# A change to a kernel

A Trainium2 kernel in raw Bass. Each change is traced through the code before it is run; then its result is given, and at the end why.

## The inputs

From the reference program:

~~~python
D_MODEL = 1024
BATCH = 1
SEQ = 256
DEPTH = 2
CHUNK = 64
N_META = 16
Q_BLOCK = 128
N_A = DEPTH // 2
N_B = DEPTH - N_A
ALPHA = (2.0 * DEPTH) ** 0.25
BETA = (8.0 * DEPTH) ** -0.25
CONV_W = 31
N_HEADS = 8
HEAD_DIM = D_MODEL // N_HEADS // 2
V_DIM = 2 * HEAD_DIM
ROT_DIM = HEAD_DIM // 4
ROPE_THETA = 500000.0
N_GROUPS = 4
EXPERTS_PER_GROUP = 4
N_EXPERTS = N_GROUPS * EXPERTS_PER_GROUP
TOP_K = 2
D_EXPERT = D_MODEL // 2
EPS = 1e-5
kernel_name = "yoco_conformer_diffattn_hmoe_trunk"
_drawn_inputs = setup_inputs
def setup_inputs(seed: int = 0) -> dict:
    key = jax.random.key(seed)
    ks = jax.random.split(key, 32)
    f32 = jnp.float32
    def nrm(k, shape, scale):
        return jax.random.normal(k, shape, f32) * scale
    d = D_MODEL
    qkw = N_HEADS * 2 * HEAD_DIM
    vw = N_HEADS * V_DIM
    return {
        "x": nrm(ks[0], (BATCH, SEQ, d), 1.0),
        "meta_tokens": nrm(ks[1], (N_META, d), 1.0),
        "conv_w_pw1": nrm(ks[2], (N_A, d, 2 * d), d ** -0.5),
        "conv_b_pw1": nrm(ks[3], (N_A, 2 * d), 0.01),
        "conv_w_dw": nrm(ks[4], (N_A, CONV_W, d), CONV_W ** -0.5),
        "conv_b_dw": nrm(ks[5], (N_A, d), 0.01),
        "conv_ln_g": 1.0 + nrm(ks[6], (N_A, d), 0.02),
        "conv_ln_b": nrm(ks[7], (N_A, d), 0.01),
        "conv_w_pw2": nrm(ks[8], (N_A, d, d), BETA * d ** -0.5),
        "conv_b_pw2": nrm(ks[9], (N_A, d), 0.01),
        "kv_w_k": nrm(ks[10], (d, qkw), d ** -0.5),
        "kv_w_v": nrm(ks[11], (d, vw), BETA * d ** -0.5),
        "attn_w_q": nrm(ks[12], (N_B, d, qkw), d ** -0.5),
        "attn_lam_q1": nrm(ks[13], (N_B, HEAD_DIM), 0.1),
        "attn_lam_k1": nrm(ks[14], (N_B, HEAD_DIM), 0.1),
        "attn_lam_q2": nrm(ks[15], (N_B, HEAD_DIM), 0.1),
        "attn_lam_k2": nrm(ks[16], (N_B, HEAD_DIM), 0.1),
        "attn_subln_g": 1.0 + nrm(ks[17], (N_B, V_DIM), 0.02),
        "attn_w_o": nrm(ks[18], (N_B, vw, d), BETA * vw ** -0.5),
        "post_ln_g": 1.0 + nrm(ks[19], (DEPTH, 2, d), 0.02),
        "post_ln_b": nrm(ks[20], (DEPTH, 2, d), 0.01),
        "moe_w_group": nrm(ks[21], (DEPTH, d, N_GROUPS), d ** -0.5),
        "moe_b_group": nrm(ks[22], (DEPTH, N_GROUPS), 0.01),
        "moe_w_expert": nrm(ks[23], (DEPTH, d, N_EXPERTS), d ** -0.5),
        "moe_b_expert": nrm(ks[24], (DEPTH, N_EXPERTS), 0.01),
        "moe_w1": nrm(ks[25], (DEPTH, N_EXPERTS, d, D_EXPERT), d ** -0.5),
        "moe_w3": nrm(ks[26], (DEPTH, N_EXPERTS, d, D_EXPERT), d ** -0.5),
        "moe_w2": nrm(ks[27], (DEPTH, N_EXPERTS, D_EXPERT, d), BETA * D_EXPERT ** -0.5),
    }
def setup_inputs(seed=0):
    import zlib
    import numpy as np
    out = dict(_drawn_inputs(seed))
    spreads = {}
    factors = {'conv_b_pw1': 7.674,
     'conv_b_dw': 6.997,
     'conv_ln_g': 4.821,
     'conv_ln_b': 8.0,
     'conv_b_pw2': 4.125,
     'attn_lam_q1': 3.794,
     'attn_lam_k1': 5.185,
     'attn_lam_q2': 3.748,
     'attn_lam_k2': 4.821,
     'attn_subln_g': 64.912,
     'moe_b_group': 6.059,
     'moe_b_expert': 107.837}
    for name, (base, spread) in spreads.items():
        noise = np.random.default_rng([zlib.crc32(name.encode()), seed]).standard_normal(out[name].shape)
        drawn = base * np.exp(spread * noise) if base else spread * noise
        out[name] = __import__('jax').numpy.asarray(drawn.astype(out[name].dtype))
    for name, factor in factors.items():
        out[name] = (out[name] * factor).astype(out[name].dtype)
    return out
~~~

## The kernel

This version passes the check below. Parts that the changes do not touch are left out, as marked.

~~~python
import math
from contextlib import ExitStack
import numpy as np
import concourse.bass as bass
from concourse import mybir
F32 = mybir.dt.float32
I32 = mybir.dt.int32
U32 = mybir.dt.uint32
ALU = mybir.AluOpType
ACT = mybir.ActivationFunctionType
AX = mybir.AxisListType.X
P = 128
D = 1024
NC_ = D // P
SEQ = 256
META = 16
T0 = SEQ + META
CHUNK = 64
TAPS = 31
PAD = TAPS - 1
HEADS = 8
HEAD_DIM = 64
ROT = HEAD_DIM // 4
GROUPS = 4
PER_GROUP = 4
EXPERTS = GROUPS * PER_GROUP
DE = 512
DEPTH = 2
ALPHA = (2.0 * DEPTH) ** 0.25
EPS = 1e-5
LAM_INIT = 0.8 - 0.6 * math.exp(-0.3 * 1)
THETA = 500000.0
SLOTS = 32
MAX_ITEMS = (2 * T0 + EXPERTS * (SLOTS - 1)) // SLOTS
MIN_ITEMS = 2 * SEQ // SLOTS
WRITTEN = MIN_ITEMS - P // SLOTS
TILES = [(T0 + P - 1) // P, SEQ // P]
TOKENS = [T0, SEQ]
QUARTERS = 4
BRICK = 4096
RING = 9
AHEAD = RING // 3
FIXED = [AHEAD, 0]
GROUPS_OF_TURNS = (EXPERTS + 2) // 3
ORDER = 3 * GROUPS_OF_TURNS + 1
LIVE_GROUPS = ORDER + EXPERTS
BIG = 3.0e38
DVE_CHUNKS = 5
ROWS = 32
ROUNDS = (TAPS + 3) // 4
PIECES = NC_ // 2
DIAGS = (NC_ - DVE_CHUNKS) * TAPS
CONV_BANKS = ((4, 5, 6, 7), (0, 1, 2, 3), (4, 5, 6, 7))
SUM_BANK = (4, 0, 5)
MEAN_BANK = (1, 4, 4)
FULL = len(range(0, T0, SLOTS))
CONST_AT = {}
def make_constants():
    parts, at = [], 0
    def put(name, a):
        nonlocal at
        a = np.broadcast_to(np.asarray(a, np.float32), (P, np.asarray(a).shape[-1]))
        CONST_AT[name] = (at, at + a.shape[1])
        parts.append(a)
        at += a.shape[1]
    put("ident", np.eye(P))
    put("before", np.triu(np.ones((P, P)), 1))
    put("ones", np.ones((1, P)))
    put("mean_d", np.full((1, P), 1.0 / D))
    put("fold", np.tile(np.eye(ROWS), (P // ROWS, 1)))
    put("slot", np.arange(SLOTS)[None])
    put("neg4", np.arange(4)[None] - 16.0)
    put("full", [list(range(0, T0, SLOTS))])
    put("minus_e", -np.arange(EXPERTS)[None])
    put("expert", np.arange(EXPERTS)[None])
    put("turn0", np.arange(ORDER)[None] - FIXED[0])
    put("turn1", np.arange(ORDER)[None] - FIXED[1])
    put("scaled_ident", np.eye(P) * ALPHA)
    t = np.arange(3)[None] * P + np.arange(P)[:, None]
    put("valid", (t < T0).astype(np.float32))
    put("far", np.tile((t >= T0) * 1.0e6, (1, 2)))
    put("eps", [[EPS]])
    half = ROT // 2
    inv = np.float32(THETA) ** (-np.arange(0, ROT, 2, dtype=np.float32) / np.float32(ROT))
    ang = np.arange(T0, dtype=np.float32)[None] * inv.astype(np.float32)[:, None]
    cos, sin = np.ones((P, T0), np.float32), np.zeros((P, T0), np.float32)
    for base in (0, HEAD_DIM):
        for k in range(half):
            cos[base + k] = cos[base + half + k] = np.cos(ang[k])
            sin[base + k] = -np.sin(ang[k])
            sin[base + half + k] = np.sin(ang[k])
    CONST_AT["late"] = (at, None)
    put("cos", cos)
    put("sin", sin)
    for i in range(2):
        q = META + i * P + np.arange(P)
        keys = np.arange(KEYS[i])
        cid = lambda p: np.where(p < META, 0, 1 + (p - META) // CHUNK)
        put(f"mask{i}", np.where(cid(keys)[None] <= cid(q)[:, None], 0.0, -BIG))
    return np.ascontiguousarray(np.concatenate(parts, axis=1), dtype=np.float32)
KEYS = [META + P, T0]
CONSTS = make_constants()
VEC_AT = {"b_pw1": 0, "b_dw": 16, "ln_g": 24, "ln_b": 32, "b_pw2": 40, "post_g": 48, "post_b": 80, "subln": 112}
VEC_ROWS = 113
SWAP = [k + 8 if k < 8 else k - 8 if k < 16 else k for k in range(32)]
def trunk(nc, a, out):
    with ExitStack() as ctx:
        def sb(name, shape, dt=F32):
            return ctx.enter_context(nc.sbuf_tensor(name, shape, dt))
        sems = {}
        def sem(name):
            if name not in sems:
                sems[name] = ctx.enter_context(nc.semaphore(name))
            return sems[name]
        ring = sb("ring", [P, RING, BRICK])
        const = sb("const", [P, CONSTS.shape[1]])
        vec = sb("vec", [P, VEC_ROWS])
        wdw = sb("wdw", [P, TAPS * NC_])
        wr = sb("wr", [P, 2, NC_, 20])
        br = sb("br", [1, 2, 20])
        lamv = sb("lamv", [P, 4, HEAD_DIM])
        tok = sb("tok", [P, 3, D])
        xT = sb("xT", [P, NC_, T0])
        work = sb("work", [P, 7104])
        small = sb("small", [P, 736])
        tab = sb("tab", [1, 2, LIVE_GROUPS + 1], I32)
        biggest_i = sb("biggest_i", [1, 1], I32)
        qswp = sb("qswp", [P, SEQ])
        pos_i = sb("pos_i", [P, 2, 6], I32)
        ps = ctx.enter_context(nc.psum_tensor("ps", [P, 8, 512], F32))
        ybuf = [nc.dram_tensor(f"ybuf{l}", (MAX_ITEMS * SLOTS, D), F32, kind="Internal").ap() for l in range(2)]
        def cst(name):
            lo, hi = CONST_AT[name]
            return const[:, lo:hi]
        ident = cst("ident")
        def view(lo, *dims, rows=P):
            n = int(np.prod(dims))
            v = work[0:rows, lo:lo + n]
            if len(dims) == 2:
                v = v.rearrange("p (a b) -> p a b", b=dims[1])
            return v
        def scores_of(i):
            if i == 0:
                return ps[:, 0, :].rearrange("p (c k) -> p c k", c=2)[:, :, 0:KEYS[0]]
            return ps[:, 2:4, 0:KEYS[1]]
        def m_bank(c):
            return (0, 1, 2, 3, 6, 7, 0, 1)[c]
        def diag(i):
            return tok[:, :, :].rearrange("p j d -> p (j d)")[:, i * ROWS:(i + 1) * ROWS]
        glu = view(0, NC_, PAD + T0)
        cv = view(2416, NC_, T0)
        sq = view(4592, NC_, T0)
        sig = view(4592, 2, T0)
        partial = [[view(5136, 2, T0), view(5680, 2, T0)], [view(6224, 2, T0), sig]]
        vrow = view(5200, 3, P)
        xg, hs = view(0, 256), view(256, 256)
        ysb = view(1440, 2, 256)
        xTg = view(768, NC_, SLOTS)
        hT = view(1024, 4, SLOTS)
        pick = view(1152, 3, SLOTS)
        peq = view(1248, 6, SLOTS)
        wdiag = view(2048, 4, P)
        late_eq, late_pick = view(1440, 6, SLOTS), view(1632, 3, SLOTS)
        late_pickT = view(6656, 3 * P, rows=SLOTS)
        y_late = view(0, D, rows=SLOTS)
        stacked = work[0:80, 7040:7056]
        def sum_bank(j, half):
            return ((6, 7), (5, 2), (0, 3))[j][half]
        rows_of = [[view(2560, 2, D), view(4608, 2, D)],
                   [view(2560, 2, D), xT[:, :, :].rearrange("p c t -> p (c t)")[:, 0:2 * D].rearrange("p (a b) -> p a b", b=D)]]
        lnrow = view(4608, 2, D)
        def z_rows(j):
            return rows_of[0][j][:, 0, :] if j < 2 else rows_of[0][0][:, 1, :]
        kT = view(0, HEADS, T0)
        qT = view(2176, HEADS, SEQ)
        otok = qT
        oT = view(0, HEADS, SEQ)
        raw = view(4224, 2, T0)
        swp = view(4768, T0)
        qz = view(4224, 4, SEQ)
        prob = view(5248, 2, 2 * T0)
        pdT = view(6336, 2, 3 * P)
        vtok = tok
        rstd = view(0, T0)
        std = view(T0, T0)
        o_ = 0
        def sm(n, *dims):
            nonlocal o_
            v = small[:, o_:o_ + n]
            o_ += n
            if len(dims) == 2:
                v = v.rearrange("p (a b) -> p a b", b=dims[1])
            if len(dims) == 3:
                v = v.rearrange("p (a b c) -> p a b c", b=dims[1], c=dims[2])
            return v
        lg = sm(60, 3, 20)
        gmax, gsum, gw, sel = sm(3), sm(3), sm(3), sm(3)
        geq, gex, cand, gone = sm(12, 3, 4), sm(12, 3, 4), sm(12, 3, 4), sm(12, 3, 4)
        el, oh1, oh2, el2 = sm(12, 3, 4), sm(12, 3, 4), sm(12, 3, 4), sm(12, 3, 4)
        m1, m2, e2, wsum = sm(3), sm(3), sm(3), sm(3)
        wts = sm(6, 2, 3)
        AA = sm(96, 2, 3, 16)
        Asum = sm(48, 3, 16)
        rk, bs, pos = sm(6), sm(6), sm(6)
        nit, table, ebase = sm(16), sm(LIVE_GROUPS + 1), sm(16)
        key, srt, srt2, turn_of = sm(16), sm(16), sm(16), sm(16)
        osum, orms = sm(16), sm(16)
        live16, live, live2 = sm(16), sm(1), sm(1)
        bn, mv, tstd, trs, centre = sm(12), sm(6, 3, 2), sm(3), sm(3), sm(3)
        lam2, lame, nlam, subg = sm(2), sm(2), sm(1), sm(1)
        mx, den, rden, r2 = sm(4, 2, 2), sm(4, 2, 2), sm(4, 2, 2), sm(2)
        alpha_b = sm(8)
        big, bige = sm(1), sm(16)
        begun, groups6 = sm(1), sm(GROUPS_OF_TURNS)
        assert o_ <= 736
        lgT = view(544, 3 * P)
        PROD, PROD2, PROD3, PROD4 = 990, 1300, 1600, 1900
        def prod4(lo, dims):
            v = work[:, lo:lo + int(np.prod(dims))]
            return v.rearrange("p (a b c) -> p a b c", b=dims[1], c=dims[2])
        def V(name, k):
            return vec[:, VEC_AT[name] + k:VEC_AT[name] + k + 1]
        def tap(k, c):
            return wdw[:, k * NC_ + c:k * NC_ + c + 1]
        def sq_of(l):
            return sq if l == 0 else view(2176, NC_, SEQ)
        stream = [xT, xT[:, :, META:T0]]
        def brick(b):
            return ring[:, b % RING, :]
        PW1, PW2, E0 = 0, 4, 6
        KB = E0 + 3 * EXPERTS
        VB, QB, OB, E1 = KB + 2, KB + 4, KB + 6, KB + 8
        START = [E0, E1]
        def first_items(engine, l, turn, n, smallest=0):
            _, values = nc.values_load_multi_w_load_instructions(
                tab[0:1, l, bass.ds(turn, n)], engines=[engine.engine], min_val=smallest, max_val=MAX_ITEMS)
            return values
        def arrived(b, half, it=0):
            return sem(f"brick{b % RING}_{half}"), (b // RING + 1 + it) * 16
        block = ctx.enter_context(nc.Block())
        @block.sync
        def _(sp):
            def load_half(b, half, k, src):
                dst = brick(b).rearrange("p (k n) -> p k n", k=k)
                r = slice(half * k // 2, (half + 1) * k // 2)
                sp.dma_start(dst[:, r, :], src[:, r, :]).then_inc(sem(f"brick{b % RING}_{half}"), 16)
            sp.dma_start(tok[0:META, 0, :], a["meta_tokens"]).then_inc(sem("in_x"), 16)
            sp.dma_start(tok[META:P, 0, :], a["x"][0, 0:P - META, :]).then_inc(sem("in_x"), 16)
            sp.dma_start(tok[:, 1, :], a["x"][0, P - META:2 * P - META, :]).then_inc(sem("in_x"), 16)
            sp.wait_ge(sem("tok_zero"), 1)
            sp.dma_start(tok[0:META, 2, :], a["x"][0, 2 * P - META:SEQ, :]).then_inc(sem("in_x"), 16)
            pw1 = a["conv_w_pw1"][0].rearrange("(k p) (s n) -> p k s n", p=P, s=2)
            for b in range(4):
                if b == 1:
                    sp.wait_ge(sem("in_vec"), 16 * 10)
                for s in range(2):
                    sp.dma_start(brick(b).rearrange("p (k s n) -> p k s n", k=NC_, s=2)[:, :, s, :],
                                 pw1[:, :, s, b * 256:(b + 1) * 256]).then_inc(sem(f"brick{b}_{s}"), 16)
            def dense(b, w, half):
                for part in range(2):
                    if b > PW2 + 1:
                        sp.wait_ge(*arrived(b - 2, part))
                    load_half(b, part, NC_, w.rearrange("(k p) n -> p k n", p=P)[:, :, half * 512:(half + 1) * 512])
            for half in range(2):
                dense(PW2 + half, a["conv_w_pw2"][0], half)
            IN_FLIGHT = 4
            HALVES = ((0, 0), (1, 0), (0, 1), (1, 1), (2, 0), (2, 1))
            EARLIER = tuple((m - 3, half) for m, half in HALVES[len(HALVES) - IN_FLIGHT:]) + HALVES
            def expert(l, b, e, waits, it=0):
                for i, (m, half) in enumerate(HALVES):
                    if half == 0:
                        waits[m]()
                    m_before, half_before = EARLIER[i]
                    sp.wait_ge(*arrived(b + m_before, half_before, it))
                    w = a[("moe_w1", "moe_w3", "moe_w2")[m]]
                    src = w[l, e] if isinstance(e, int) else w[l, bass.ds(e, 1)].rearrange("o r n -> (o r) n")
                    load_half(b + m, half, NC_ if m < 2 else 4, src.rearrange("(k p) n -> p k n", p=P))
            def skip(b, it):
                for i, (m, half) in enumerate(HALVES):
                    m_before, half_before = EARLIER[i]
                    sp.wait_ge(*arrived(b + m_before, half_before, it))
                    sp.sem_inc(sem(f"brick{(b + m) % RING}_{half}"), 16)
            def hold(name, n):
                return lambda: sp.wait_ge(sem(name), n)
            nothing = lambda: None
            def experts(l, first_waits):
                b = START[l]
                for e in range(FIXED[l]):
                    expert(l, b + 3 * e, e, first_waits[3 * e:3 * e + 3])
                if not FIXED[l]:
                    first_waits[0]()
                    sp.wait_ge(sem("biggest_ready"), 1)
                    biggest = sp.value_load(biggest_i[0:1, 0:1], min_val=0, max_val=EXPERTS - 1)
                    expert(l, b, biggest, [nothing] * 3)
                sp.wait_ge(sem("tab_ready"), l + 1)
                sp.wait_ge(sem("order_ready"), l + 1)
                def nth_expert(turn):
                    return sp.value_load(tab[0:1, l, bass.ds(turn + ORDER, 1)], min_val=FIXED[l], max_val=EXPERTS - 1)
                if not FIXED[l]:
                    expert(l, b + 3, nth_expert(1), [nothing] * 3)
                    lo, hi = first_items(sp, l, 2, 2)
                    with sp.If(hi - lo):
                        expert(l, b + 6, nth_expert(2), [nothing] * 3)
                    with sp.Else():
                        skip(b + 6, 0)
                def later(bb, turn, it=0):
                    n, _, lo, hi = first_items(sp, l, turn - (AHEAD - 1), 4)
                    w13 = lambda: sp.wait_ge(sem(f"h_ready{l}"), n + 1)
                    w2 = lambda: sp.wait_ge(sem(f"y_ready{l}"), n + 1)
                    with sp.If(hi - lo):
                        expert(l, bb, nth_expert(turn), [w13, nothing, w2], it)
                    with sp.Else():
                        skip(bb, it)
                with sp.Fori(0, 4) as it:
                    for k in range(3):
                        later(b + RING + 3 * k, it * 3 + (k + AHEAD), it)
                later(b + RING * 5, EXPERTS - 1)
            experts(0, [nothing] * 3 + [hold("pw1_ready", 2 * k + 2) for k in range(4)]
                    + [hold("m_ready0", 4), hold("m_ready0", 8)])
            sp.wait_ge(sem("y_late_ready"), 4)
            for n, (b, w) in enumerate(((KB, a["kv_w_k"]), (VB, a["kv_w_v"]), (QB, a["attn_w_q"][0]), (OB, a["attn_w_o"][0]))):
                for half in range(2):
                    dense(b + half, w, half)
            experts(1, [hold("m_ready1", 8)])
            for j in range(2):
                for h in range(2):
                    cols = slice(h * 512, (h + 1) * 512)
                    sp.wait_ge(sem("out_half"), 2 * j + h + 1)
                    sp.dma_start(out[0, j * P:(j + 1) * P, cols], rows_of[1][j][:, 0, cols]).then_inc(sem("stored"), 16)
            sp.wait_ge(sem("stored"), 64)
        def heads(pool):
            pool.wait_ge(sem("rope_ready"), NC_)
            pool.memset(qz[64:128, 0:4:2, :], 0.0).then_inc(sem("qz_ready"), 1)
            pool.memset(qz[0:64, 1:4:2, :], 0.0).then_inc(sem("qz_ready"), 1)
            pool.wait_ge(sem("qz_ready"), 2)
            pool.memset(pdT[:, 0, P:2 * P], 0.0).then_inc(sem("pdT_zero"), 1)
            pool.memset(pdT[:, 1, 2 * P:3 * P], 0.0).then_inc(sem("pdT_zero"), 1)
            pool.wait_ge(sem("pdT_zero"), 2)
            for h in range(HEADS):
                pool.wait_ge(sem("rope_ready"), NC_ + h + 1)
                if h >= 2:
                    pool.wait_ge(sem("scores_ready"), 2 * h - 2)
                for c in range(2):
                    r = slice(64 * c, 64 * c + 64)
                    pool.tensor_copy(qz[r, 2 * (h % 2) + c, :], qT[r, h, :]).then_inc(sem("qz_ready"), 1)
                    pool.wait_ge(sem("qz_ready"), 2 * h + c + 3)
        @block.gpsimd
        def _(pool):
            pool.memset(glu[:, :, 0:PAD], 0.0).then_inc(sem("pad_zero"), 1)
            pool.memset(tok[:, 2, :], 0.0).then_inc(sem("tok_zero"), 1)
            def fill(l):
                rest = ybuf[l][WRITTEN * SLOTS:, :].rearrange("(a p) d -> p a d", p=P)
                blocks = (MAX_ITEMS - WRITTEN) * SLOTS // P
                pool.dma_start(rest, const[:, 0:D].unsqueeze(1).broadcast_to([P, blocks, D])).then_inc(sem("y_filled"), 16)
            pool.wait_ge(sem("in_const"), 16)
            pool.wait_ge(sem("in_const_late"), 16)
            pool.wait_ge(sem("mean_ready"), 1)
            fill(0)
            def scale(l):
                T = TOKENS[l]
                pool.wait_ge(sem("rstd_ready"), l + 1)
                pool.wait_ge(sem("logits_ready"), l + 1)
                for p in range(PIECES):
                    piece = stream[l][:, 2 * p:2 * p + 2, 0:T]
                    pool.tensor_tensor(piece, piece, rstd[:, 0:T].unsqueeze(1).broadcast_to([P, 2, T]), ALU.mult).then_inc(sem("scaled"), 1)
            for l in range(2):
                scale(l)
                pool.wait_ge(sem("tab_ready"), l + 1)
                n = pool.value_load(tab[0:1, l, EXPERTS:EXPERTS + 1], min_val=MIN_ITEMS, max_val=MAX_ITEMS)
                pool.wait_ge(sem(f"y_stored{l}_0"), ((n + 1) >> 1) * 16)
                pool.wait_ge(sem(f"y_stored{l}_1"), (n >> 1) * 16 + 16)
                pool.sem_inc(sem("rows_stored"), 1)
                pool.wait_ge(sem("pos_ready"), l + 1)
                for j in range(TILES[l]):
                    rows = min(P, TOKENS[l] - j * P)
                    for c in range(2):
                        dst = rows_of[l][j][0:rows, c, :] if j < 2 else tok[32 + 32 * c:32 + 32 * c + rows, j, :]
                        pool.indirect_dma_start(
                            out=dst, out_offset=None, in_=ybuf[l],
                            in_offset=bass.IndirectOffsetOnAxis(ap=pos_i[0:rows, l, c * 3 + j:c * 3 + j + 1], axis=0),
                        ).then_inc(sem(f"rows{j}{c}"), 16)
                pool.wait_ge(sem(f"xT_ready{l}"), n + 1)
                pool.sem_inc(sem("items_over"), 1)
                pool.sem_inc(sem("rows_stored"), 1)
                if l == 0:
                    heads(pool)
                    fill(1)
        @block.tensor
        def _(pe):
            pe.wait_ge(sem("in_const"), 16)
            pe.wait_ge(sem("in_x"), 64)
            for j in range(3):
                rows = min(P, T0 - j * P)
                for q in range(2):
                    for c in range(4):
                        last = pe.transpose(ps[:, 2 * j + q, c * rows:(c + 1) * rows],
                                            tok[0:rows, j, (4 * q + c) * P:(4 * q + c + 1) * P], ident[0:rows, 0:rows])
                    last.then_inc(sem("x_turned"), 1)
            pe.wait_ge(sem("x_moved"), 6)
            for c in range(NC_):
                if c >= 2:
                    pe.wait_ge(sem("glu_ready"), c - 1)
                w = brick(c // 2).rearrange("p (k s n) -> p k s n", k=NC_, s=2)
                for s in range(2):
                    if c % 2 == 0:
                        pe.wait_ge(*arrived(c // 2, s))
                    for k in range(NC_):
                        last = pe.matmul(ps[:, 2 * (c % 2) + s, 0:T0], w[:, k, s, (c % 2) * P:(c % 2 + 1) * P],
                                         xT[:, k, :], start=(k == 0), stop=(k == NC_ - 1))
                last.then_inc(sem("pw1_ready"), 1)
                if c == 0:
                    pe.wait_ge(sem("in_vec"), 16 * 10)
                    pe.transpose(ps[:, 6, 0:VEC_ROWS], vrow[0:VEC_ROWS, 0, :], ident[0:VEC_ROWS, 0:VEC_ROWS])
                    pe.transpose(ps[:, 7, 0:P], vrow[:, 1, :], ident)
                    pe.transpose(ps[:, 7, P:P + 120], vrow[0:120, 2, :], ident[0:120, 0:120]).then_inc(sem("vec_turned"), 1)
            def add_means(turn, src, T, chunks):
                for k in chunks:
                    first, final = (k == 0), (k == NC_ - 1)
                    if turn == 0 and k >= DVE_CHUNKS:
                        pe.wait_ge(sem("conv_moved"), k - DVE_CHUNKS + 1)
                    else:
                        pe.wait_ge(sem("conv_ready" if turn == 0 else f"r_ready{turn - 1}"), k + 1)
                    last = pe.matmul(ps[:, MEAN_BANK[turn], 0:T], cst("mean_d"), src[:, k, 0:T], start=first, stop=final)
                if final:
                    last.then_inc(sem("mean_ready"), 1)
            def keep_warm(bank, n):
                for _ in range(n):
                    pe.matmul(ps[:, bank, :], ident, const[:, 0:512], start=True, stop=True)
            def add_squares(turn, squares, T):
                for k in range(NC_):
                    if k % 2 == 0:
                        pe.wait_ge(sem("sq_ready"), PIECES * turn + k // 2 + 1)
                    last = pe.matmul(ps[:, 5, 0:T], cst("mean_d"), squares[:, k, 0:T], start=(k == 0), stop=(k == NC_ - 1))
                last.then_inc(sem("var_ready"), 1)
            def fold_router():
                pe.wait_ge(sem("in_layers"), 192)
                for l in range(2):
                    for k in range(NC_):
                        last = pe.matmul(ps[0:1, 6, 20 * l:20 * l + 20], V("post_b", 16 * l + k), wr[:, l, k, :],
                                         start=(k == 0), stop=(k == NC_ - 1), skip_group_check=True)
                last.then_inc(sem("router_offset"), 1)
            def tokens(j, half):
                return pe.matmul(ps[:, sum_bank(j, half), :], cst("scaled_ident"), tok[:, j, half * 512:(half + 1) * 512],
                                 start=True, stop=False)
            def combine(l):
                def late_rows(j, half, final):
                    rows = min(P, TOKENS[l] - j * P)
                    return pe.matmul(ps[0:rows, sum_bank(j, half), :], late_pickT[:, j * P:j * P + rows],
                                     y_late[:, half * 512:(half + 1) * 512], start=False, stop=final)
                def weighted_rows(j, half):
                    for c in range(2):
                        pe.wait_ge(sem(f"rows{j}{c}"), 16 * l + 16)
                        last = pe.matmul(ps[:, sum_bank(j, half), :], wdiag[:, 2 * j + c, :],
                                         rows_of[l][j][:, c, half * 512:(half + 1) * 512], start=False, stop=(c == 1))
                    return last
# ... lines 456 to 475 left out
            def project_and_norm(l, b0, src, ready):
                T = TOKENS[l]
# ... lines 478 to 515 left out
                def raw_logits(pieces):
                    for k in (2 * p + i for p in pieces for i in range(2)):
                        pe.wait_ge(sem("centred"), PIECES * (1 + l) + k // 2 + 1)
                        last = pe.matmul(ps[0:20, 6, 0:T], wr[:, l, k, :], stream[l][:, k, 0:T], start=(k == 0), stop=(k == NC_ - 1))
                    return last
# ... lines 521 to 558 left out
            def turn_gathered(l, g, first):
                pe.wait_ge(sem(f"xg_moved{l}"), g + 1)
                if not first:
                    pe.wait_ge(sem(f"xT_ready{l}"), g)
                for m in range(2):
                    last = pe.transpose(ps[:, 3, m * P:(m + 1) * P], xg[:, m * P:(m + 1) * P], ident)
                last.then_inc(sem(f"xg_turned{l}"), 1)
            def item(l, g, b, it):
                w1 = brick(b).rearrange("p (k n) -> p k n", k=NC_)
                w3 = brick(b + 1).rearrange("p (k n) -> p k n", k=NC_)
# ... lines 569 to 591 left out
                for k in range(4):
                    if k == 2 and l == 0:
                        turn_gathered(l, g + 1, False)
                    if k % 2 == 0:
# ... lines 596 to 600 left out
            def mixture(l):
# ... lines 602 to 614 left out
                pe.wait_ge(sem("order_ready"), l + 1)
                live_groups = pe.value_load(tab[0:1, l, LIVE_GROUPS:LIVE_GROUPS + 1], min_val=1, max_val=GROUPS_OF_TURNS)
                def expert(b, lo, hi, it):
                    with pe.If(hi - lo):
                        with pe.Fori(lo, hi) as g:
                            item(l, g, b, it)
                with pe.Fori(0, live_groups) as it:
                    at = first_items(pe, l, it * 3, 4)
                    for k in range(3):
                        expert(START[l] + 3 * k, at[k], at[k + 1], it)
            def conv_rounds(i, rounds):
                c = DVE_CHUNKS + i
                for n in rounds:
                    taps = range(4 * n, min(4 * n + 4, TAPS))
                    pe.wait_ge(sem("diag_ready"), i * TAPS + taps[-1] + 1)
                    for k in taps:
                        for r in range(4):
                            rows = slice(ROWS * r, ROWS * (r + 1))
                            last = pe.matmul(ps[ROWS * (k % 4):ROWS * (k % 4 + 1), CONV_BANKS[i][r], 0:T0],
                                             diag(i * TAPS + k)[rows, :], glu[rows, c, k:k + T0],
                                             start=(k < 4), stop=(k >= TAPS - 4), skip_group_check=True)
                return last
            def sum_partials(i):
                pe.wait_ge(sem("partial_moved"), 2 * i + 2)
                for r in range(4):
                    last = pe.matmul(ps[ROWS * r:ROWS * (r + 1), SUM_BANK[i], 0:T0], cst("fold"),
                                     partial[i % 2][r // 2][:, r % 2, :], start=True, stop=True, skip_group_check=True)
                last.then_inc(sem("conv_summed"), 1)
# ... lines 643 to 687 left out
            UNITS = 2 * HEADS
            def queries(c, part):
                w = brick(QB + c // 4).rearrange("p (k n) -> p k n", k=NC_)
                pe.wait_ge(*arrived(QB + c // 4, part))
                if part == 0 and c > 0:
                    pe.wait_ge(sem("kq_moved"), NC_ + c)
                for k in range(4 * part, 4 * part + 4):
                    last = pe.matmul(ps[:, 1, 0:SEQ], w[:, k, (c % 4) * P:(c % 4 + 1) * P],
                                     xT[:, k, META:T0], start=(k == 0), stop=(k == NC_ - 1))
                if part == 1:
                    last.then_inc(sem("kq_ready"), 1)
# ... lines 699 to 702 left out
            def scores(u):
                h, i = u // 2, u % 2
                pe.wait_ge(sem("rope_ready"), NC_ + h + 1)
                if u >= 2:
                    pe.wait_ge(sem("scores_moved"), u - 1)
                pe.wait_ge(sem("qz_ready"), 2 * h + 4)
                for c in range(2):
                    last = pe.matmul(scores_of(i)[:, c, :], qz[:, 2 * (h % 2) + c, i * P:(i + 1) * P],
                                     kT[:, h, 0:KEYS[i]], start=True, stop=True)
                last.then_inc(sem("scores_ready"), 1)
            def turn_probs(u):
                i = u % 2
                pe.wait_ge(sem("pd_ready"), u + 1)
                if u == 0:
                    pe.wait_ge(sem("v_moved"), 8)
                if u >= 2:
                    pe.wait_ge(sem("pdT_ready"), u - 1)
                for j in range((KEYS[i] + P - 1) // P):
                    w = min(P, KEYS[i] - j * P)
                    last = pe.transpose(ps[0:w, 4 + u % 2, j * P:(j + 1) * P], prob[:, u % 2, j * P:j * P + w], ident)
                last.then_inc(sem("pd_turned"), 1)
            def values(u):
                h, i = u // 2, u % 2
                pe.wait_ge(sem("pdT_ready"), u + 1)
                if u >= 2:
                    pe.wait_ge(sem("o_squared"), u - 1)
                n = (KEYS[i] + P - 1) // P
                for j in range(n):
                    last = pe.matmul(ps[:, 6 + u % 2, 0:P], pdT[:, u % 2, j * P:(j + 1) * P],
                                     vtok[:, j, h * P:(h + 1) * P], start=(j == 0), stop=(j == n - 1))
                last.then_inc(sem("pv_ready"), 1)
            scores(0)
            for u in range(UNITS + 2):
# ... lines 736 to 741 left out
                if u >= 2:
                    values(u - 2)
            keep_warm(4, 4)
            for i in range(2):
# ... lines 746 to 756 left out
        def _(act):
# ... lines 758 to 771 left out
            def move(dst, src):
                return act.activation(dst, src, ACT.Copy)
# ... lines 774 to 780 left out
            def build_diags(first, last):
                for i in range(first, last):
                    act.activation(diag(i), cst("fold"), ACT.Copy, scale=tap(i % TAPS, DVE_CHUNKS + i // TAPS)).then_inc(sem("diag_ready"), 1)
            def late_inputs():
                act.dma_start(const[:, late:], a["consts"][:, late:]).then_inc(sem("in_const_late"), 16)
                for l in range(2):
                    act.dma_start(wr[:, l, :, 0:GROUPS], a["moe_w_group"][l].rearrange("(k p) n -> p k n", p=P)).then_inc(sem("in_layers"), 16)
                    act.dma_start(wr[:, l, :, GROUPS:20], a["moe_w_expert"][l].rearrange("(k p) n -> p k n", p=P)).then_inc(sem("in_layers"), 16)
                    act.dma_start(br[0:1, l, 0:GROUPS], a["moe_b_group"][l:l + 1, :]).then_inc(sem("in_layers"), 16)
                    act.dma_start(br[0:1, l, GROUPS:20], a["moe_b_expert"][l:l + 1, :]).then_inc(sem("in_layers"), 16)
            def lam_inputs():
                for k, name in enumerate(("attn_lam_q1", "attn_lam_k1", "attn_lam_q2", "attn_lam_k2")):
                    act.dma_start(lamv[:, k, :], a[name].broadcast_to([P, HEAD_DIM])).then_inc(sem("in_layers"), 16)
# ... lines 794 to 807 left out
            def move_partials(i):
                act.wait_ge(sem("conv_done"), i + 1)
                for h in range(2):
                    if i == 1 and h == 1:
                        act.wait_ge(sem("glu_ready"), NC_)
                    b = CONV_BANKS[i][2 * h]
                    move(partial[i % 2][h], ps[:, b:b + 2, 0:T0]).then_inc(sem("partial_moved"), 1)
            def move_sum(i):
                act.wait_ge(sem("conv_summed"), i + 1)
                act.activation(cv[:, DVE_CHUNKS + i, :], ps[:, SUM_BANK[i], 0:T0], ACT.Identity,
                               bias=V("b_dw", DVE_CHUNKS + i)).then_inc(sem("conv_moved"), 1)
# ... lines 819 to 823 left out
            move_sum(2)
            def norm(turn, src, squares, dst, T, func, gain, bias):
                for p in range(PIECES):
                    act.wait_ge(sem("centred"), PIECES * turn + p + 1)
                    act.activation(squares[:, 2 * p:2 * p + 2, 0:T], src[:, 2 * p:2 * p + 2, 0:T], ACT.Square).then_inc(sem("sq_ready"), 1)
                act.wait_ge(sem("var_ready"), turn + 1)
                act.activation(std[:, 0:T], ps[:, 5, 0:T], ACT.Sqrt, bias=cst("eps")).then_inc(sem("std_ready"), 1)
                for c in range(NC_):
                    if c % 2 == 0:
                        act.wait_ge(sem("scaled"), PIECES * turn + c // 2 + 1)
                    act.activation(dst[:, c, 0:T], src[:, c, 0:T], func, scale=gain(c),
                                   bias=bias(c)).then_inc(sem("normed"), 1)
# ... lines 836 to 848 left out
            def mixture(l):
                act.wait_ge(sem("tab_ready"), l + 1)
                n = act.value_load(tab[0:1, l, EXPERTS:EXPERTS + 1], min_val=MIN_ITEMS, max_val=MAX_ITEMS)
                act.wait_ge(sem("y_filled"), 16 * l + 16)
                act.wait_ge(sem(f"xg_ready{l}"), 1)
# ... lines 854 to 862 left out
                if l == 0:
                    rows = T0 - 2 * P
                    for c in range(2):
                        act.activation(stacked[32 + 32 * c:32 + 32 * c + rows, :], ident[0:rows, 0:rows], ACT.Copy,
                                       scale=wts[0:rows, c, 2:3]).then_inc(sem("weights_turned"), 1)
                def item(g, buf, turn):
                    act.wait_ge(sem(f"h_ready{l}"), g + 2)
                    act.activation(hs[64:128, :], ps[0:64, 0, 0:256], ACT.Silu).then_inc(sem(f"silu_ready{l}"), 1)
                    act.wait_ge(sem(f"xg_ready{l}"), g + 2)
                    act.wait_ge(sem(f"xg_turned{l}"), g + 1)
                    move(xg, ps[:, 2, 0:256]).then_inc(sem(f"xg_moved{l}"), 1)
                    act.wait_ge(sem(f"y_ready{l}"), g + 2)
                    act.wait_ge(sem(f"y_stored{l}_{buf}"), turn * 16 + 16)
                    move(ysb[:, buf, :], ps[:, 1, 0:256]).then_inc(sem(f"y_moved{l}"), 1)
                    act.wait_ge(sem(f"y_moved{l}"), g + 1)
                    act.dma_start(ybuf[l][bass.ds(g * SLOTS, SLOTS), :].rearrange("s (q c) -> q s c", q=QUARTERS),
                                  ysb[:, buf, :]).then_inc(sem(f"y_stored{l}_{buf}"), 16)
                m = n - 1
                with act.If(m & 1):
                    item(0, 1, 0)
                with act.Fori(m & 1, m - 1, 2) as g:
                    item(g, 0, g >> 1)
                    item(g + 1, 1, (g + 1) >> 1)
                act.wait_ge(sem(f"h_ready{l}"), n + 1)
                act.activation(hs[64:128, :], ps[0:64, 0, 0:256], ACT.Silu).then_inc(sem(f"silu_ready{l}"), 1)
# ... lines 888 to 894 left out
            def turn_back(j):
                rows_ = min(P, T0 - j * P)
                act.wait_ge(sem("z_turned"), 2 * j + 1)
                for c in range(4):
                    act.activation(xT[:, c, j * P:j * P + rows_], ps[:, sum_bank(j, 0), c * rows_:(c + 1) * rows_], ACT.Identity,
                                   scale=V("post_g", 8 + c), bias=V("post_b", 8 + c)).then_inc(sem("xT_back"), 1)
            def combine(l):
                for j in range(TILES[l]):
# ... lines 903 to 905 left out
                    if l == 0:
                        act.wait_ge(sem("trs_ready"), j + 1)
                        for h in range(2):
                            cols = slice(h * 512, (h + 1) * 512)
                            src = rows_of[0][j][:, 0, cols] if h == 0 and j < 2 else ps[0:rows_, sum_bank(j, h), :]
                            last = act.activation(z_rows(j)[0:rows_, cols], src, ACT.Identity, scale=trs[0:rows_, j:j + 1], bias=centre[0:rows_, j:j + 1])
                        last.then_inc(sem("z_ready0"), 1)
# ... lines 913 to 929 left out
            def move_queries(c):
                act.wait_ge(sem("kq_ready"), NC_ + c + 1)
                move(qT[:, c, :], ps[:, 1, 0:SEQ]).then_inc(sem("kq_moved"), 1)
# ... lines 933 to 936 left out
            UNITS = 2 * HEADS
            def move_probs(u):
                i, b = u % 2, u % 2
                act.wait_ge(sem("pd_turned"), u + 1)
                if u >= 2:
                    act.wait_ge(sem("pv_ready"), u - 1)
                else:
                    act.wait_ge(sem("pdT_zero"), 2)
                full = KEYS[i] // P
                move(pdT[:, b, 0:full * P], ps[:, 4 + b, 0:full * P])
                move(pdT[0:META, b, full * P:(full + 1) * P],
                     ps[0:META, 4 + b, full * P:(full + 1) * P]).then_inc(sem("pdT_ready"), 1)
            def move_output(u):
                h, i = u // 2, u % 2
                o = ps[:, 6 + i, 0:P]
                act.wait_ge(sem("pv_ready"), u + 1)
                act.wait_ge(sem("scores_ready"), 2 * h + 2)
                move(otok[:, h, i * P:(i + 1) * P], o)
                act.activation(ps[:, 6 + i, P:2 * P], o, ACT.Square,
                               accum_out=osum[:, u:u + 1]).then_inc(sem("o_squared"), 1)
            for u in range(UNITS):
                i = u % 2
                if i == 0 and 3 <= u // 2 + 2 < HEADS:
                    move_queries(u // 2 + 2)
                act.wait_ge(sem("max_ready"), u + 1)
# ... lines 962 to 991 left out
        def _(dve):
            steps = [0]
            def step(ins):
                steps[0] += 1
                ins.then_inc(sem("dve_step"), 1)
                dve.wait_ge(sem("dve_step"), steps[0])
            def begin(ins):
                steps[0] += 1
                ins.then_inc(sem("dve_step"), 1)
                return steps[0]
            def after(count):
                dve.wait_ge(sem("dve_step"), count)
# ... lines 1004 to 1014 left out
            def gate(c):
                dve.wait_ge(sem("sig_ready"), c + 1)
                dve.scalar_tensor_tensor(glu[:, c, PAD:], ps[:, 2 * (c % 2), 0:T0], V("b_pw1", c), sig[:, c % 2, :],
                                         ALU.add, ALU.mult).then_inc(sem("glu_ready"), 1)
# ... lines 1019 to 1038 left out
            def scale_router():
                dve.wait_ge(sem("router_offset"), 1)
                step(dve.tensor_tensor(br[0:1, :, :], br[0:1, :, :], ps[0:1, 6, 0:40].rearrange("p (l n) -> p l n", l=2), ALU.add))
                for l in range(2):
                    gain = vec[:, VEC_AT["post_g"] + 16 * l:VEC_AT["post_g"] + 16 * l + NC_]
                    step(dve.tensor_tensor(wr[:, l, :, :], wr[:, l, :, :], gain.unsqueeze(2).broadcast_to([P, NC_, 20]), ALU.mult))
                dve.engine_nop().then_inc(sem("router_scaled"), 1)
            def norm(turn, src, T, src_sem, src_n=NC_):
                def over_chunks(t):
                    return t[:, 0:T].unsqueeze(1).broadcast_to([P, 2, T])
                dve.wait_ge(sem(src_sem), src_n)
                dve.wait_ge(sem("mean_ready"), turn + 1)
                for p in range(PIECES):
                    piece = src[:, 2 * p:2 * p + 2, 0:T]
                    dve.tensor_tensor(piece, piece, over_chunks(ps[:, MEAN_BANK[turn], :]), ALU.subtract).then_inc(sem("centred"), 1)
                if turn == 0:
                    scale_router()
                dve.wait_ge(sem("std_ready"), turn + 1)
                dve.wait_ge(sem("sq_ready"), PIECES * (turn + 1))
                if turn:
                    dve.reciprocal(rstd[:, 0:T], std[:, 0:T]).then_inc(sem("rstd_ready"), 1)
                    dve.wait_ge(sem("rstd_ready"), turn)
                    return
                step(dve.reciprocal(rstd[:, 0:T], std[:, 0:T]))
# ... lines 1063 to 1065 left out
            def residual(l):
                T = TOKENS[l]
                dve.wait_ge(sem("x_scaled"), l + 1)
                for c in range(NC_):
                    dve.wait_ge(sem(f"m_ready{l}"), c + 1)
                    dve.tensor_tensor(stream[l][:, c, 0:T], stream[l][:, c, 0:T], ps[:, m_bank(c), 0:T], ALU.add).then_inc(sem(f"r_ready{l}"), 1)
            def last_dim(t, n, m):
                return t.unsqueeze(2).broadcast_to([P, n, m])
            def post_and_route(l):
# ... lines 1075 to 1085 left out
                G = lg[:, 0:n, 0:4]
                def first_max(values, maxv, onehot):
                    step(dve.tensor_reduce(maxv[:, 0:n], values, AX, ALU.max))
                    step(dve.tensor_tensor(geq[:, 0:n, :], values, last_dim(maxv[:, 0:n], n, 4), ALU.is_equal))
                    step(dve.tensor_tensor(cand[:, 0:n, :], geq[:, 0:n, :], neg4, ALU.mult))
                    step(dve.tensor_reduce(sel[:, 0:n], cand[:, 0:n, :], AX, ALU.min))
                    step(dve.tensor_tensor(onehot[:, 0:n, :], neg4, last_dim(sel[:, 0:n], n, 4), ALU.is_equal))
# ... lines 1093 to 1107 left out
                dve.tensor_tensor(Asum[:, 0:n, :], AA[:, 0, 0:n, :], AA[:, 1, 0:n, :], ALU.add).then_inc(sem("picks_ready"), 1)
                fixed, turns = FIXED[l], cst(f"turn{l}")
                if fixed:
                    step(dve.tensor_copy(turn_of[:, 0:fixed], turns[:, 0:fixed]))
# ... lines 1112 to 1155 left out
                after(made_pre)
                made_table = begin(dve.tensor_reduce(table[:, 0:n17], pre, AX, ALU.add))
                made_own = begin(dve.tensor_tensor(own, own, cst("expert").unsqueeze(1).broadcast_to([P, 16, 16]), ALU.mult))
                after(made_table)
                made_ahead = begin(dve.tensor_tensor(ahead, ahead, items16, ALU.mult))
                dve.tensor_copy(tab[0:1, l, 0:ORDER], table[0:1, 0:ORDER]).then_inc(sem("tab_ready"), 1)
                after(made_own)
                made_experts = begin(dve.tensor_reduce(table[:, ORDER:LIVE_GROUPS], own, AX, ALU.add))
                after(made_ahead)
                made_ebase = begin(dve.tensor_reduce(ebase, ahead, AX, ALU.add))
                step(dve.tensor_tensor(groups6, table[:, 0:EXPERTS + 2:3], table[:, EXPERTS:EXPERTS + 1].broadcast_to([P, GROUPS_OF_TURNS]), ALU.is_lt))
                step(dve.tensor_reduce(table[:, LIVE_GROUPS:], groups6, AX, ALU.add))
                after(made_experts)
                dve.tensor_copy(tab[0:1, l, ORDER:], table[0:1, ORDER:]).then_inc(sem("order_ready"), 1)
                dve.wait_ge(sem("ranks_ready"), l + 1)
                pr, pb = prod4(PROD4, (2, n, 16)), prod4(PROD, (2, n, 16))
# ... lines 1172 to 1193 left out
                dve.wait_ge(sem(f"pos_next{l}"), 1)
                step(dve.tensor_scalar(begun, table[:, EXPERTS:EXPERTS + 1], -float(SLOTS), 2.0 * SLOTS, ALU.mult, ALU.add))
                step(dve.tensor_scalar(rk2, pos2, begun, None, ALU.add))
                for c in range(2):
# ... lines 1198 to 1220 left out
            def move_gathered(l, g, first):
                dve.wait_ge(sem(f"xg_turned{l}"), g + 1)
                if not first:
                    dve.wait_ge(sem(f"h_ready{l}"), g + 1)
                dve.tensor_copy(xTg.rearrange("p (q m) s -> p m q s", m=2),
                                ps[:, 3, 0:256].rearrange("p (m q s) -> p m q s", m=2, q=QUARTERS)).then_inc(sem(f"xT_ready{l}"), 1)
            def mixture(l):
                dve.wait_ge(sem("tab_ready"), l + 1)
                n = dve.value_load(tab[0:1, l, EXPERTS:EXPERTS + 1], min_val=MIN_ITEMS, max_val=MAX_ITEMS)
                move_gathered(l, 0, True)
                with dve.Fori(0, n) as g:
# ... lines 1232 to 1243 left out
                def rows_in(j):
                    return min(P, TOKENS[l] - j * P)
                done = 0 if l == 0 else 6
                def halves(j):
                    first = rows_of[l][j][:, 0, 0:512] if j < 2 else ps[0:rows_in(j), sum_bank(j, 0), :]
                    return first, ps[0:rows_in(j), sum_bank(j, 1), :]
                def add(j, c):
                    first, row = rows_of[l][j][:, 0, 0:512], rows_of[l][j][:, c, 0:512]
                    dve.wait_ge(sem("half_ready"), done + 2 * j + 1)
                    dve.wait_ge(sem(f"rows{j}{c}"), 16 * l + 16)
                    so_far = ps[:, sum_bank(j, 0), :] if c == 0 else first
                    step(dve.scalar_tensor_tensor(first, row, wts[:, c, j:j + 1], so_far, ALU.mult, ALU.add))
                def stats(j):
                    n = rows_in(j)
                    for h in range(2):
                        dve.wait_ge(sem("half_ready"), done + 2 * j + h + 1)
                        step(dve.bn_stats(bn[0:n, 6 * h:6 * h + 6], halves(j)[h]))
                    dve.bn_aggr(mv[0:n, j, :], bn[0:n, :]).then_inc(sem("stats_ready"), 1)
# ... lines 1262 to 1310 left out
            def rotate(dst, src, partners, T, lo):
                step(dve.stream_shuffle(partners, src, SWAP))
                step(dve.tensor_tensor(partners, partners, cst("sin")[:, lo:lo + T], ALU.mult))
                step(dve.tensor_tensor(dst, src, cst("cos")[:, lo:lo + T], ALU.mult))
                dve.tensor_tensor(dst, dst, partners, ALU.add).then_inc(sem("rope_ready"), 1)
            def rotate_queries(c):
                dve.wait_ge(sem("rope_ready"), NC_ + c)
                dve.wait_ge(sem("kq_moved"), NC_ + c + 1)
                rotate(qT[:, c, :], qT[:, c, :], qswp[:, :], SEQ, META)
# ... lines 1320 to 1329 left out
            def mask_and_max(u):
# ... lines 1331 to 1337 left out
                dve.scalar_tensor_tensor(s, scores_of(i), HEAD_DIM ** -0.5,
                                         cst(f"mask{i}").unsqueeze(1).broadcast_to([P, 2, w]),
                                         ALU.mult, ALU.add).then_inc(sem("scores_moved"), 1)
                dve.wait_ge(sem("scores_moved"), u + 1)
                dve.tensor_reduce(mx[:, b, :], s, AX, ALU.max, negate=True).then_inc(sem("max_ready"), 1)
            def difference(u):
                i, b = u % 2, u % 2
                w = KEYS[i]
                dve.wait_ge(sem("exp_ready"), 2 * u + 2)
                step(dve.reciprocal(rden[:, b, :], den[:, b, :]))
                step(dve.tensor_tensor(r2[:, b:b + 1], rden[:, b, 1:2], nlam, ALU.mult))
                step(dve.tensor_scalar(prob[:, b, 0:w], prob[:, b, 0:w], rden[:, b, 0:1], None, ALU.mult))
                dve.scalar_tensor_tensor(prob[:, b, 0:w], prob[:, b, T0:T0 + w], r2[:, b:b + 1], prob[:, b, 0:w],
                                         ALU.mult, ALU.add).then_inc(sem("pd_ready"), 1)
            for u in range(2 * HEADS + 1):
                if u < 2 * HEADS:
                    mask_and_max(u)
                if u >= 1:
                    difference(u - 1)
                if u % 2 == 0 and 3 <= u // 2 + 2 < HEADS:
                    rotate_queries(u // 2 + 2)
            dve.wait_ge(sem("ostd_ready"), 1)
# ... lines 1360 to 1372 left out
def kernel(**inputs):
    import concourse.bacc as bacc
    from concourse.bass_utils import run_bass_kernel_spmd
    nc = bacc.Bacc("TRN2", target_bir_lowering=False, num_devices=1)
    arrays, aps = {}, {}
    for name, value in {**inputs, "consts": CONSTS}.items():
        v = np.ascontiguousarray(value)
        arrays[f"in_{name}"] = v
        aps[name] = nc.dram_tensor(f"in_{name}", v.shape, mybir.dt.from_np(v.dtype), kind="ExternalInput").ap()
    out = nc.dram_tensor("out", (1, SEQ, D), F32, kind="ExternalOutput").ap()
    trunk(nc, aps, out)
    return run_bass_kernel_spmd(nc, [arrays], core_ids=[0]).results[0]["out"]
~~~

## The check

Each version is built for the chip and then run in the instruction-level simulator with its race detector on. The run must end, and the outputs must be finite and agree with the reference within bounds. A version can fail by a data race, a semaphore race, a deadlock, NaN or inf, wrong values, a read of memory that it has not written, or a refusal by the build. The simulator fills memory that was never written with NaN and refuses most reads of bytes that still belong to an earlier tile. The race detector takes semaphore waits and drains, with what follows from them, as order. Queue order serves between TensorE's matmuls and transposes, except in the row-tile case below; on another engine it does not order a compute instruction's write after an earlier compute instruction's read, whatever the distance. It also counts as data races, when nothing orders them, two engines on one PSUM bank and 32-partition quadrant, reads included; two matmuls from different row tiles of one tiling mode into one bank and quadrant; and two Pool instructions in which different Q7 cores both read or both write the same 16 partitions, the cores being counted from each operand's start partition. A wait on an engine's compute instruction covers its earlier compute instructions. Most reads of SBUF or PSUM bytes last written under another tensor's name are refused, padding included.

## Change 1, to the kernel above

~~~diff
--- before.py
+++ after.py
@@ -233,7 +233,8 @@
         START = [E0, E1]
         def first_items(engine, l, turn, n, smallest=0):
             _, values = nc.values_load_multi_w_load_instructions(
-                tab[0:1, l, bass.ds(turn, n)], engines=[engine.engine], min_val=smallest, max_val=MAX_ITEMS)
+                tab[0:1, l, bass.ds(turn, n)], engines=[engine.engine], min_val=smallest, max_val=MAX_ITEMS,
+                skip_runtime_bounds_check_because="the table holds running sums of item counts, which are 0 to MAX_ITEMS for any routing")
             return values
         def arrived(b, half, it=0):
             return sem(f"brick{b % RING}_{half}"), (b // RING + 1 + it) * 16
~~~

### Trace

1. The diff has one hunk, in `first_items`. It adds a keyword, `skip_runtime_bounds_check_because="..."`, to `nc.values_load_multi_w_load_instructions`. It touches register loads from `tab[0:1, l, bass.ds(turn, n)]`. The slice, engine list, `min_val=smallest` and `max_val=MAX_ITEMS` are unchanged. No semaphore, PSUM bank, buffer or shape is altered.

2. The callers come first. On SP, `first_items(sp, l, 2, 2)` runs for layer 1 only, since `FIXED = [3, 0]`, and `later` calls `first_items(sp, l, turn - (AHEAD - 1), 4)`. On PE, `mixture` calls `first_items(pe, l, it * 3, 4)`. The effect is confined to these loads, which then have no runtime check on the loaded number.

3. Do the indices stay inside the table part that holds running sums? `GROUPS_OF_TURNS` is (16+2)//3 = 6, `ORDER` is 19, `LIVE_GROUPS` is 35 and `tab` has 36 entries per layer. PE runs `it` from 0 to at most 5: the first trip reads 0..3, a middle trip (it = 2) reads 6..9, and the last reads 15..18. Entry 18 is `ORDER - 1`. SP with `it` = 0, k = 0 has turn 3 and reads 1..4; it = 2, k = 1 has turn 10 and reads 8..11; it = 3, k = 2 has turn 14 and reads 12..15. The closing call has turn 15 and reads 13..16. The `(2, 2)` call reads 2..3. No read reaches the expert numbers that start at entry 19.

4. Are those entries written before each load, without the time that the check took? The writer is `dve.tensor_copy(tab[0:1, l, 0:ORDER], table[0:1, 0:ORDER]).then_inc(sem("tab_ready"), 1)`. SP waits `tab_ready` and `order_ready` at l + 1 before any of its calls. PE waits `order_ready` at l + 1 before loading `live_groups`. DVE signals `order_ready` from a later compute instruction, and a wait on an engine's compute instruction covers its earlier compute instructions. Both orders come from semaphores, not from elapsed time.

5. Could a later write overtake a load that now runs sooner or later? Layer 0 uses row `tab[0:1, 0, ...]` and layer 1 uses row 1; the printed writes select the row by l. No printed line rewrites a row after its layer's semaphore, so no write-after-read case arises.

6. Is the reason given true? `MAX_ITEMS` = (544 + 16·31)//32 = 1040//32 = 32. With counts c_e adding to 544, each expert takes at most (c_e + 31)/32 items, so the total is an integer at most 32. Layer 1 has 512 picks, giving 1008//32 = 31. A running sum lies between 0 and the total. The table is made by `dve.tensor_reduce(table[:, 0:n17], pre, AX, ALU.add)`. The construction of `pre` falls in the omitted part of `post_and_route`, so its contents are not checked further. The routing code is untouched, so loaded values match those of the version that passed; a check that never fired is all that goes.

7. Does anything else depend on the check? `hi - lo` feeds `If`, and `pe.Fori(lo, hi)` bounds the loop; both take the declared range through `min_val` and `max_val`, which remain. `n` feeds `sp.wait_ge(sem(f"h_ready{l}"), n + 1)`, with n in 0..32, as before. The check printed no increment that any wait counts, so semaphore totals on `h_ready`, `y_ready` and the brick semaphores stay as they were.

8. Does faster SP issue break the ring? Each reload in `later` is still held by `waits[m]()` and by `sp.wait_ge(*arrived(...))` before `load_half`. In `skip`, `sp.sem_inc` still follows the same `arrived` wait. Those waits gate overwriting the brick, whatever the sequencer's pace; PE's use of a brick is in omitted parts of `item` but its waits are unaltered.

9. Is the keyword itself legal? Its name carries a reason string, and the call has keyword arguments already. The Trainium skill does not say which keywords this loader takes; an unknown name would stop the build at the first call. Nothing on the page shows such a rejection.

10. No race, deadlock or bound violation follows from the printed lines. The riskiest access is PE's last load of entries 15..18, closed by `ORDER = 3 * GROUPS_OF_TURNS + 1` and the `order_ready` wait. The remaining doubt is acceptance of the keyword by the builder. The forecast is a pass.

Verdict before the run: it passes the check (chance of passing: 92 in 100).

### Result

The version was refused by the build.

~~~text
loaded_wait: it waits on a semaphore against a value that is loaded from memory and that nothing bounds; a chip waits for ever on a negative one: load it with value_load(min_val=, max_val=), which asserts them, or wait against max(value, 0): ['PE_tmp_1966', 'PE_tmp_2009', 'PE_tmp_2065', 'PE_tmp_2108', 'PE_tmp_2164', 'PE_tmp_2207', 'PE_tmp_2997', 'PE_tmp_3044', 'PE_tmp_3096', 'PE_tmp_3139', 'PE_tmp_3191', 'PE_tmp_3234', 'SP_tmp_155', 'SP_t
~~~

## Trying a fix

The build refuses semaphore waits on loaded values that nothing bounds. The added `skip_runtime_bounds_check_because` removed the asserts behind `min_val=smallest`. On SP, `later` loads four values, and its first, `n`, reaches the `h_ready` and `y_ready` waits as n + 1. On PE, `at[k]` starts `pe.Fori(lo, hi)`; `g` reaches `turn_gathered`, which waits for g + 1 on `xg_moved` and g on `xT_ready`. The list has twelve PE names before the SP ones, where it is cut after `SP_tmp_155`; which value each names is not shown. Step 7 wrongly took the declared range as enough. Every value that feeds a wait needs an asserted load. SP's `lo` and `hi` only feed `If`, so they can keep the skip; PE's table load gets its check back.

~~~diff
--- before.py
+++ after.py
@@ -232,8 +232,8 @@
         VB, QB, OB, E1 = KB + 2, KB + 4, KB + 6, KB + 8
         START = [E0, E1]
-        def first_items(engine, l, turn, n, smallest=0):
+        def first_items(engine, l, turn, n, smallest=0, waited=False):
+            because = {} if waited else {"skip_runtime_bounds_check_because": "the table holds running sums of item counts, which are 0 to MAX_ITEMS for any routing"}
             _, values = nc.values_load_multi_w_load_instructions(
-                tab[0:1, l, bass.ds(turn, n)], engines=[engine.engine], min_val=smallest, max_val=MAX_ITEMS,
-                skip_runtime_bounds_check_because="the table holds running sums of item counts, which are 0 to MAX_ITEMS for any routing")
+                tab[0:1, l, bass.ds(turn, n)], engines=[engine.engine], min_val=smallest, max_val=MAX_ITEMS, **because)
             return values
         def arrived(b, half, it=0):
@@ -306,5 +306,6 @@
                         skip(b + 6, 0)
                 def later(bb, turn, it=0):
-                    n, _, lo, hi = first_items(sp, l, turn - (AHEAD - 1), 4)
+                    n = sp.value_load(tab[0:1, l, bass.ds(turn - (AHEAD - 1), 1)], min_val=0, max_val=MAX_ITEMS)
+                    lo, hi = first_items(sp, l, turn, 2)
                     w13 = lambda: sp.wait_ge(sem(f"h_ready{l}"), n + 1)
                     w2 = lambda: sp.wait_ge(sem(f"y_ready{l}"), n + 1)
@@ -621,5 +622,5 @@
                             item(l, g, b, it)
                 with pe.Fori(0, live_groups) as it:
-                    at = first_items(pe, l, it * 3, 4)
+                    at = first_items(pe, l, it * 3, 4, waited=True)
                     for k in range(3):
                         expert(START[l] + 3 * k, at[k], at[k + 1], it)
~~~

SP's `n` now comes from a checked `value_load` at turn - 2, and PE's four values are checked as in the passing version. SP's `lo` and `hi` still come from entries turn and turn + 1, at most 15 and 16, so no count or wait changes. Remaining risks are that the builder also objects to an unchecked value in `If`, or that a left-out line uses another such value. A pass is likely. Chance of passing: 86 in 100.

The patched version passed the check.

The pass confirms that asserted loads for SP's `n` and PE's table values satisfy the build; nothing ran on a chip. The patch cures the fault, but gives up the skip for those loads, `at[3]` included, which feeds only an `If` and the end of a loop. It stays for SP's `lo` and `hi`, also in the `(2, 2)` call. The cause's "Every value that feeds a wait needs an asserted load" is too strict: the message also allows `max(value, 0)`. The cause's account of `turn_gathered` counts in that function's own `g`: `item` calls it for layer 0 with `g + 1`, so for the loop's `g` the waits are for g + 2 on `xg_moved` and g + 1 on `xT_ready`. No hunk was tested alone.

## Why change 1 failed

The rule comes from the message: a semaphore wait against a value loaded from memory needs a bound that is enforced, either by the assertion of a load with `min_val=, max_val=` or by a clamp such as `max(value, 0)`. Before the change, the runtime check that each load in `first_items` made of `min_val=smallest, max_val=MAX_ITEMS` protected these waits. The declared range alone enforces nothing.

On a chip. The build refuses this version, so no program exists and nothing reaches a chip.

The trace in hindsight. Step 7 reached the deciding value and closed it wrongly with "with n in 0..32, as before"; of the `If` and the `Fori` it had just said "both take the declared range through `min_val` and `max_val`, which remain". It assumed that a declared range still bounds the number after the check that enforces it is skipped. The keyword's own name, `skip_runtime_bounds_check_because`, says that enforcement goes.

Step 6 made the same slip with "a check that never fired is all that goes". Its arithmetic holds (1040//32 = 32, 1008//32 = 31), but a fact about routing is not a bound that the builder can see on a loaded register.

Step 9 looked for a build refusal only in the keyword's spelling, and step 10 carried that doubt to the end and so named the wrong place. The patched version keeps the keyword for part of the loads and passes, so the spelling was never the fault. The index ranges of step 3 recount correctly.

To carry over. When a change drops the runtime bounds check of a register load, follow each loaded value to the semaphore waits and loop bounds it feeds, and where it reaches a wait, require a bound enforced in the code, at least against a negative value, such as an asserted load or a clamp, rather than a written reason.
